# A change to a kernel

A Trainium2 kernel in Tile. Each change is traced through the code before it is run; then its result is given, and at the end why.

## The inputs

From the reference program:

~~~python
D_MODEL = 1024
BATCH = 1
SEQ = 256
DEPTH = 2
HEAD_DIM = 64
Q_BLOCK = 128
MIX_W = 256
N_BRANCH = 4
SB_HEADS = 4
NSA_HEADS = 4
NSA_GATES = 3
CMP_LEN = 32
CMP_STRIDE = 16
SEL_LEN = 64
SEL_TOPK = 16
WINDOW = 512
RET_HEADS = 4
RET_CHUNK = 128
GLA_HEADS = 4
GLA_DK = 32
GLA_DV = 64
GLA_LOWRANK = 16
GLA_TAU = 16.0
GLA_CHUNK = 64
PEER_HEADS = 8
N_KEYS = 128
N_EXPERTS = N_KEYS * N_KEYS
PEER_TOPK = 16
PEER_QDIM = 256
PEER_BLOCK = 128
DN_ALPHA = (2 * DEPTH) ** 0.25
DN_BETA = (8 * DEPTH) ** -0.25
LN_EPS = 1e-5
NEG = -1e30
IN_WIDTHS = (
    MIX_W, MIX_W, MIX_W,
    NSA_HEADS * HEAD_DIM,
    HEAD_DIM, HEAD_DIM, HEAD_DIM, HEAD_DIM, HEAD_DIM, HEAD_DIM,
    NSA_HEADS * NSA_GATES,
    MIX_W, MIX_W, MIX_W, MIX_W,
    GLA_HEADS * GLA_DK, GLA_HEADS * GLA_DK,
    GLA_HEADS * GLA_DV, GLA_HEADS * GLA_DV,
    GLA_LOWRANK,
    N_BRANCH * D_MODEL,
)
IN_TOTAL = sum(IN_WIDTHS)
kernel_name = 'hybrid_sb_nsa_ret_gla_peer_deepnorm'
def setup_inputs(seed: int = 0) -> dict:
    key = jax.random.key(seed)
    ks = jax.random.split(key, 24)
    f32 = jnp.float32
    L = DEPTH
    def nrm(k, shape, scale):
        return jax.random.normal(k, shape, f32) * scale
    return {
        'x': nrm(ks[0], (BATCH, SEQ, D_MODEL), 1.0),
        'ln_in_g': 1.0 + nrm(ks[1], (D_MODEL,), 0.02),
        'ln_in_b': nrm(ks[2], (D_MODEL,), 0.02),
        'w_in': nrm(ks[3], (L, D_MODEL, IN_TOTAL), D_MODEL ** -0.5),
        'nsa_cmp_pos': nrm(ks[4], (L, CMP_LEN, HEAD_DIM), 0.1),
        'nsa_cmp_wk': nrm(ks[5], (L, CMP_LEN * HEAD_DIM, HEAD_DIM), (CMP_LEN * HEAD_DIM) ** -0.5),
        'nsa_cmp_wv': nrm(ks[6], (L, CMP_LEN * HEAD_DIM, HEAD_DIM), (CMP_LEN * HEAD_DIM) ** -0.5),
        'ret_gn_g': 1.0 + nrm(ks[7], (L, MIX_W), 0.02),
        'ret_gn_b': nrm(ks[8], (L, MIX_W), 0.02),
        'gla_w_alpha': nrm(ks[9], (L, GLA_LOWRANK, GLA_HEADS * GLA_DK), GLA_LOWRANK ** -0.5),
        'gla_b_alpha': nrm(ks[10], (L, GLA_HEADS * GLA_DK), 0.1),
        'gla_norm_g': 1.0 + nrm(ks[11], (L, GLA_HEADS * GLA_DV), 0.02),
        'w_branch': nrm(ks[12], (L, N_BRANCH, MIX_W, D_MODEL), DN_BETA * MIX_W ** -0.5),
        'w_out': nrm(ks[13], (L, D_MODEL, D_MODEL), DN_BETA * D_MODEL ** -0.5),
        'ln1_g': 1.0 + nrm(ks[14], (L, D_MODEL), 0.02),
        'ln1_b': nrm(ks[15], (L, D_MODEL), 0.02),
        'peer_wq': nrm(ks[16], (L, D_MODEL, PEER_HEADS * PEER_QDIM), D_MODEL ** -0.5),
        'peer_keys': nrm(ks[17], (L, PEER_HEADS, 2, N_KEYS, PEER_QDIM // 2), (PEER_QDIM // 2) ** -0.5),
        'peer_u': nrm(ks[18], (L, N_EXPERTS, D_MODEL), D_MODEL ** -0.5),
        'peer_v': nrm(ks[19], (L, N_EXPERTS, D_MODEL), DN_BETA * PEER_HEADS ** -0.5),
        'ln2_g': 1.0 + nrm(ks[20], (L, D_MODEL), 0.02),
        'ln2_b': nrm(ks[21], (L, D_MODEL), 0.02),
    }
def setup_inputs(seed=0):
    import zlib
    import numpy as np
    out = dict(_drawn_inputs(seed))
    spreads = {}
    factors = {'nsa_cmp_pos': 5.289,
     'ret_gn_g': 25.381,
     'ret_gn_b': 25.373,
     'gla_w_alpha': 4.853,
     'gla_b_alpha': 8.0,
     'gla_norm_g': 24.595,
     'nsa_cmp_wk': 3.246}
    for name, (base, spread) in spreads.items():
        noise = np.random.default_rng([zlib.crc32(name.encode()), seed]).standard_normal(out[name].shape)
        drawn = base * np.exp(spread * noise) if base else spread * noise
        out[name] = jnp.asarray(drawn.astype(out[name].dtype))
    for name, factor in factors.items():
        out[name] = (out[name] * factor).astype(out[name].dtype)
    return out
~~~

## The kernel

This version passes the check below. Parts that the changes do not touch are left out, as marked.

~~~python
import math
from contextlib import ExitStack, nullcontext
import numpy as np
import concourse.bass as bass
import concourse.tile as tile
from concourse import mybir
from concourse._compat import with_exitstack
F32 = mybir.dt.float32
F32R = mybir.dt.float32r
F16 = mybir.dt.float16
I32 = mybir.dt.int32
U32 = mybir.dt.uint32
# ... lines 13 to 16 left out
P = 128
S = 256
D = 1024
ND = D // P
# ... lines 21 to 23 left out
NEG = -1e30
NB = 128
# ... lines 26 to 31 stand in the diff
    ("glat", 9 * 128), ("ones", 128),
    ("sbmask", 128), ("sbbias", 128), ("negtri", 128), ("negones", 128),
# ... lines 34 to 44 left out
def make_consts():
    c = np.zeros((P, CWID), np.float64)
    def put(name, a):
        o, w = COFF[name]
        c[: a.shape[0], o:o + w] = a.reshape(a.shape[0], w)
    i = np.arange(P)
    s_, t_ = i[:, None], i[None, :]
    strict = (s_ < t_).astype(np.float64)
    put("sbmask", strict)
    put("sbbias", np.where(strict > 0, 0.0, NEG))
    put("negtri", -(s_ >= t_).astype(np.float64))
    put("negones", -np.ones((P, P)))
    ret = np.zeros((P, 4, 256))
    for h in range(4):
        lg = math.log1p(-(2.0 ** (-5.0 - h)))
        dg = np.where(t_ >= s_, np.exp(lg * np.maximum(t_ - s_, 0)), 0.0) * 0.125
        ret[:, h, :128] = dg
        ret[:, h, 128:] = np.exp(lg * (t_ + 128 - s_)) * 0.125
    put("ret", ret)
    glat = np.zeros((P, 9, P))
    for j in range(7):
        m = 1 << j
        ref = (t_ // (2 * m)) * 2 * m + m - 1
        upper = (t_ // m) % 2 == 1
        glat[:, j] = np.where(upper, (s_ > ref) & (s_ <= t_), (s_ > t_) & (s_ <= ref)) / 16.0
    glat[:, 7] = (s_ > t_) / 16.0
    glat[:, 8] = (s_ <= t_) / 16.0
# ... lines 72 to 89 left out
    for j in range(7):
        m = 1 << j
        full = ((s_ // (2 * m)) == (t_ // (2 * m))) & ((s_ // m) % 2 == 0)
# ... lines 93 to 96 left out
def lay_out(x, ln_in_g, ln_in_b, w_in, nsa_cmp_pos, nsa_cmp_wk, nsa_cmp_wv, ret_gn_g, ret_gn_b,
            gla_w_alpha, gla_b_alpha, gla_norm_g, w_branch, w_out, ln1_g, ln1_b,
            peer_wq, peer_keys, peer_u, peer_v, ln2_g, ln2_b):
    A = lambda v: np.ascontiguousarray(np.asarray(v))
    w_in = A(w_in)
    L = w_in.shape[0]
# ... lines 103 to 108 left out
    assert len(cols) == N_T * P
    cols += r(3228, 4096)
    wt = w_in[:, :, cols].reshape(L, ND, P, N_T + 32, P).transpose(0, 3, 2, 1, 4)
    c1 = r(512, 256) + r(1932, 256)
    c2 = r(2700, 256) + r(1216, 64) + r(1344, 64) + r(1408, 12) + r(3212, 16)
    wn1 = w_in[:, :, c1].reshape(L, 4, 2, P, 512).transpose(0, 1, 3, 2, 4)
    wn2 = w_in[:, :, c2].reshape(L, 4, 2, P, 412).transpose(0, 1, 3, 2, 4)
    pos = A(nsa_cmp_pos).reshape(L, 16, 2, 64).transpose(0, 2, 3, 1).reshape(L, P, 16)
    wk = A(nsa_cmp_wk).reshape(L, 16, P, 64).transpose(0, 2, 1, 3)
    wv = A(nsa_cmp_wv).reshape(L, 16, P, 64).transpose(0, 2, 1, 3)
    chan = np.stack([A(ret_gn_g).reshape(L, 2, P), A(ret_gn_b).reshape(L, 2, P),
                     A(gla_norm_g).reshape(L, 2, P)], axis=1).transpose(0, 3, 1, 2)
    wq = A(peer_wq).reshape(L, ND, P, 16, P).transpose(0, 3, 2, 1, 4)[:, 4:]
    wq0 = A(peer_wq)[:, :, :512].reshape(L, 4, 2, P, 512).transpose(0, 1, 3, 2, 4)
    keys = A(peer_keys).transpose(0, 4, 1, 2, 3).reshape(L, P, 16, P)
    u = A(peer_u).reshape(L, NB, P, ND, P).transpose(0, 1, 4, 3, 2)
    v = A(peer_v).reshape(L, NB, P, D)
    consts, masks, small = make_consts()
    d = dict(
        x=A(x).reshape(S, D), ln_in_g=A(ln_in_g), ln_in_b=A(ln_in_b), wt=wt, wn1=wn1, wn2=wn2, pos=pos, wk=wk, wv=wv,
        chan=chan, walpha=A(gla_w_alpha), balpha=A(gla_b_alpha).reshape(L, 1, P),
        wbr=A(w_branch).reshape(L, 4, 2, P, D), wout=A(w_out).reshape(L, ND, P, D),
# ... lines 131 to 135 left out
def trunk(ctx: ExitStack, tc: tile.TileContext, a: dict, out: bass.AP):
    nc = tc.nc
    L = a["wt"].shape[0]
    mm = nc.tensor.matmul
# ... lines 140 to 143 left out
    root = ctx.enter_context(tc.tile_pool(name="root", bufs=1))
    stream = ctx.enter_context(tc.tile_pool(name="stream", bufs=3))
    psr = ctx.enter_context(tc.tile_pool(name="psr", bufs=2, space=PSUM))
    psa = ctx.enter_context(tc.tile_pool(name="psa", bufs=2, space=PSUM))
    psb = [None]
    nx = [None, None]
    def open_nx(l):
        nx[1] = ExitStack()
        nx[0] = nx[1].enter_context(tc.tile_pool(name=f"nx{l}", bufs=1, side="right", reuse_waits="tile"))
# ... lines 153 to 161 left out
    xh = root.tile([P, ND, S], F32R, name="xh")
    xl = root.tile([P, ND, S], F32R, name="xl")
    def bank(name):
        return psr.tile([P, 512], F32, tag="rot", name=name)
    def abank(name):
        return psa.tile([P, 512], F32, tag="att", name=name)
    def two(name):
        return psb[0].tile([P, 2, 512], F32, tag="two", name=name)
    def split(raw, hi, lo, pool=False):
        act(hi, raw, AF.Copy)
# ... lines 172 to 175 left out
    last_lo, last_mm, ln_end = [None], [None], [None]
    def unit(src, shape=(P, D), pool=False, where=None, raws=None):
        raw = (raws or stream).tile(list(shape), F32, tag="raw", name="raw")
        nc.sync.dma_start(raw, src)
        hi = (where or stream).tile(list(shape), F32R, tag="hi", name="hi")
        lo = (where or stream).tile(list(shape), F32R, tag="lo", name="lo")
        split(raw, hi, lo, pool)
        return hi, lo
    def ahead(src, w, pool=False, ks_=range(4)):
        return [unit(src[k2], (P, 2, w), pool and k2 > 1, nx[0] if k2 == 3 else None) for k2 in ks_]
    def rows(us, o, w, ks_=(0, 1, 2, 3), tbs=(0, 1)):
        for tb in tbs:
            sl = slice(tb * P, (tb + 1) * P)
            for k2, (hi, lo) in zip(ks_, us):
                for j in range(2):
                    k = 2 * k2 + j
                    mm(o[:, tb, :w], xh[:, k, sl], hi[:, j, :], start=k == 0, stop=False)
                    mm(o[:, tb, :w], xh[:, k, sl], lo[:, j, :], start=False, stop=False)
                    last_mm[0] = mm(o[:, tb, :w], xl[:, k, sl], hi[:, j, :], start=False, stop=k == ND - 1)
    def three(o, ah, al, bh, bl, start, stop):
        mm(o, ah, bh, start=start, stop=False)
        mm(o, ah, bl, start=False, stop=False)
        return mm(o, al, bh, start=False, stop=stop)
    def tblock(src, o, pool=False, fresh=False):
        hi, lo = unit(src, (P, ND, P), pool)
        if fresh:
            for n, (w, x_) in enumerate(((hi, xh), (lo, xh), (hi, xl))):
                for k in range(ND):
                    last_mm[0] = mm(o, w[:, k, :], x_[:, k, :], start=n == 0 and k == 0, stop=n == 2 and k == ND - 1)
            return
        for k in range(ND):
            last_mm[0] = three(o, hi[:, k, :], lo[:, k, :], xh[:, k, :], xl[:, k, :], k == 0, k == ND - 1)
    def rsqrt_eps(var, shape, tag):
        v = tiny.tile(shape, F32, tag=tag + "v", name=tag + "v")
        nc.gpsimd.tensor_scalar(v, var, EPS, None, op0=ALU.add)
        nc.gpsimd.tensor_tensor(v, v, mhalf[:, :shape[1]], op=ALU.pow)
        return v
    def layer_norm(get, src, g_src, b_src, pool, last=None):
        g = pool.tile([P, D], F32, tag="lng", name="lng", bufs=1)
        b = pool.tile([P, D], F32, tag="lnb", name="lnb", bufs=1)
        for t_, s_ in ((g, g_src), (b, b_src)):
            nc.sync.dma_start(t_, bass.AP(tensor=s_.tensor, offset=s_.offset, ap=[[0, P], [1, D]]))
        def block(tb):
            st = tiny.tile([P, 4, 6], F32, tag="lnst", name="lnst")
            with tc.issue_after(ln_end[0].ins) if tb else nullcontext():
# ... lines 221 to 227 left out
            for k in range(2):
                c = slice(k * 512, k * 512 + 512)
                xt = x_sb[:, tb, c]
                stt(xt, src[:, tb, c], mv[:, 0:1], g[:, c], op0=ALU.subtract, op1=ALU.mult)
                ln_end[0] = stt(xt, xt, rs, b[:, c], op0=ALU.mult, op1=ALU.add)
                if last is not None:
                    nc.sync.dma_start(last[tb * P:(tb + 1) * P, c], xt)
            def turn():
                with tc.issue_after(last_mm[0].ins) if last_mm[0] else nullcontext():
                    for k in range(2):
                        pt = abank("pt")
                        for i in range(4):
                            nc.tensor.transpose(pt[:, i * P:(i + 1) * P], x_sb[:, tb, (4 * k + i) * P:(4 * k + i + 1) * P], identr)
                        ptv = pt.rearrange("p (k t) -> p k t", k=4)
                        h_ = xh[:, 4 * k:4 * k + 4, tb * P:(tb + 1) * P]
                        l_ = xl[:, 4 * k:4 * k + 4, tb * P:(tb + 1) * P]
                        act(h_, ptv, AF.Copy)
                        tt(l_, ptv, h_.bitcast(F32), op=ALU.subtract)
            return turn
# ... lines 247 to 253 left out
    def natural(y, parts, first, last, tbs=(0, 1), at=None):
        for tb in tbs:
            sl = slice(tb * P, (tb + 1) * P)
            head = [(n, c0, c0 + 512) for n in range(len(parts) - 2 if last and tb == 0 else 0) for c0 in (0, 512)]
            for n, c0, c1 in head + [(n, *c) for c in PIECES[tb if last else 0] for n in range(len(head) // 2, len(parts))]:
# ... lines 259 to 263 left out
                last_mm[0] = mm(o, al[:, sl], hi[:, c0:c1], start=False, stop=last and n == len(parts) - 1, skip_group_check=True)
                if at and at[0] == (c0, n):
                    at[1]()
    def accumulators(es, name):
        py = es.enter_context(tc.tile_pool(name=name, bufs=1, space=PSUM, reuse_waits="tile"))
        return [[py.tile([P, 512], F32, name=f"y{tb}{h}") for h in range(2)] for tb in range(2)]
    def mixing(l, us, turn):
        with ExitStack() as es:
            mg = es.enter_context(tc.tile_pool(name=f"mg{l}", bufs=1, side="right"))
            mix = mg.tile([P, ND, S], F32, name="mix")
            mh = mg.tile([P, ND, S], F32R, name="mh")
            ml = mg.tile([P, ND, S], F32R, name="ml")
            eb = es.enter_context(ExitStack())
            psb[0] = eb.enter_context(tc.tile_pool(name=f"psb{l}", bufs=2, space=PSUM, reuse_waits="tile"))
            at = eb.enter_context(tc.tile_pool(name=f"at{l}", bufs=1, reuse_waits="tile"))
            tmp = eb.enter_context(tc.tile_pool(name=f"tmp{l}", bufs=1, reuse_waits="tile"))
# ... lines 280 to 329 stand in the diff
                us = [unit(a["wbr"][l, n, c]) for c in range(2)]
                if n == 2:
                    wo_us.append(unit(a["wout"][l, 0]))
                oh, ol = oT[n]
                per = 2 if n == 2 else 4
                for d0 in range(0, ND, per):
                    if n == 2:
                        o = (bank, abank)[d0 // 2 % 2]("o_p")
                    else:
                        o = two("o_p").rearrange("p r c -> p (r c)")
                    for i in range(per):
                        d = d0 + i
                        for c in range(2):
                            hi, lo = us[c]
# ... lines 344 to 347 left out
                    g_, m_ = gates[n][:, sl, :], mix[:, sl, :]
# ... lines 349 to 355 left out
                first.append(n)
            def stick_breaking():
                ob = abank("ob")
                obv = ob.rearrange("p (j t) -> p j t", j=2)
                for hb in range(2):
                    z = two("z")
                    for par in range(2):
# ... lines 363 to 368 stand in the diff
                    act(e, e, AF.Exp, scale=-1.0)
                    act(e, e, AF.Ln, bias=onec)
                    sp = tmp.tile([P, 2, 384], F32, tag="sbsp", name="sbsp")
                    stt(sp, zv, 0.0, e, op0=ALU.max, op1=ALU.add)
                    for q in (0, 256):
                        tt(sp[:, :, q:q + P], sp[:, :, q:q + P], C("sbmask")[:, None, :].to_broadcast([P, 2, P]), op=ALU.mult)
                    for par in range(2):
# ... lines 376 to 381 stand in the diff
                    act(w[:, :, P:2 * P], z[:, :, P:2 * P], AF.Exp)
                    wd = w.rearrange("p r (j t) -> p r j t", j=3)[:, :, 0::2, :]
                    act(wd, wd, AF.Exp)
                    for par in range(2):
                        rows = slice(64 * par, 64 * par + 64)
                        h = 2 * hb + par
# ... lines 388 to 393 stand in the diff
                for src, nm in ((kc0, "bk"), (vc0, "bv")):
                    b_ = at.tile([P, 16, 15], F32, name=nm)
                    sv = src.rearrange("p (b i j) -> p b i j", b=16, i=8)
                    for j in range(2):
                        rows = slice(64 * j, 64 * j + 64)
                        for i1 in range(2):
                            tt(b_[rows, 8 * i1:8 * i1 + 8, :].rearrange("p i c -> p c i"),
                               sv[rows, i1:i1 + 15, :, j],
                               pos[rows, None, 8 * i1:8 * i1 + 8].to_broadcast([64, 15, 8]), op=ALU.add)
# ... lines 403 to 415 stand in the diff
                mm(cr[:, :64], C("sel")[:15, :], vc, start=True, stop=True)
                vbd = at.tile([P, 2, P], F32, name="vbd")
# ... lines 418 to 423 stand in the diff
                nc.vector.memset(pc, 0.0)
                for tb in range(2):
                    for h in range(4):
                        base, hb = (h % 2) * 64, h // 2
                        rows = slice(base, base + 64)
# ... lines 429 to 434 stand in the diff
                       cb[:, :, par::2, :], op=ALU.add)
# ... lines 436 to 443 left out
                smv = sm.rearrange("p (b h) -> p b h", b=2)
# ... lines 445 to 459 stand in the diff
                    for tb in range(2):
                        w_ = (tb + 1) * P
                        sc = tmp.tile([P, 4, w_], F32, tag=f"w{2 * tb + 2}", name="nsc")
                        bk = two("nse")
                        bv_ = bk.rearrange("p r (j s) -> p r j s", j=2)
                        for par in range(2):
                            rows = slice(par * 64, par * 64 + 64)
                            for hb in range(2):
# ... lines 468 to 473 stand in the diff
                        for h in range(4):
                            last_exp[0] = act(sc[:, h, :], sc[:, h, :], AF.Exp, bias=mx[:, h:h + 1], accum_out=sm[:, h:h + 1])
# ... lines 476 to 486 stand in the diff
                        mm(obv[par * 64:par * 64 + 64, :, 128:256], vv(1), pT[:, 1, par::2, 128:256], start=False, stop=br == 1, skip_group_check=True)
                out_split(1, obv)
            def finish(n, og, sil_t, gi, bi):
                pt = abank("fpt")
                for tb in range(2):
                    for c in range(2):
                        nc.tensor.transpose(pt[:, (c * 2 + tb) * P:(c * 2 + tb + 1) * P], og[:, tb, c * P:(c + 1) * P], ident)
                y = tmp.tile([P, 2, S], F32, tag="fy", name="fy")
                ptv = pt.rearrange("p (c t) -> p c t", c=2)
                for c in range(2):
                    if bi is not None:
                        ts(y[:, c], ptv[:, c], chan[:, gi, c:c + 1], chan[:, bi, c:c + 1], op0=ALU.mult, op1=ALU.add)
                    else:
                        ts(y[:, c], ptv[:, c], chan[:, gi, c:c + 1], None, op0=ALU.mult)
                tt(y, y, sil_t, op=ALU.mult)
                out_split(n, y)
            def retention():
                dc = C("ret").rearrange("p (h t) -> p h t", h=4)
                o = abank("ro")
                ov = o.rearrange("p (b h d) -> p b h d", b=2, h=4)
                for hb in range(2):
                    z = two("rz")
                    for par in range(2):
# ... lines 510 to 515 stand in the diff
                    tt(w[:, :, 256:384], z[:, :, 256:384], dc[:, hs, 0:128], op=ALU.mult)
                    for par in range(2):
                        h = 2 * hb + par
                        vv = lambda sb: v1[:, sb, 256 + h * 64:256 + (h + 1) * 64]
# ... lines 520 to 525 stand in the diff
                st = tiny.tile([P, 8, 6], F32, tag="rst", name="rst")
                mv = tiny.tile([P, 8, 2], F32, tag="rmv", name="rmv")
                for g in range(8):
                    nc.vector.bn_stats(st[:, g, :], ogv[:, g, :])
                    nc.vector.bn_aggr(mv[:, g, :], st[:, g, :])
# ... lines 531 to 537 stand in the diff
                    sl = slice(tb * P, (tb + 1) * P)
                    mm(x0[:, sl], lrT[:, sl], wal, start=True, stop=False)
                    mm(x0[:, sl], C("ones")[:1, :], bal, start=False, stop=True)
                e = tmp.tile([P, S], F32, tag="gae", name="gae")
                act(e, x0[:, :S], AF.Abs)
                act(e, e, AF.Exp, scale=-1.0)
# ... lines 544 to 549 stand in the diff
                for tb in range(2):
                    sl = slice(tb * P, (tb + 1) * P)
                    f = tmp.tile([P, 8, P], F32, tag="w4", name="gf")
                    fa, fb = abank("gfa"), abank("gfb")
                    mm(fa, ls[:, tb, :], T[:, 0:4, :].rearrange("p j t -> p (j t)"), start=True, stop=True)
                    mm(fb[:, 0:384], ls[:, tb, :], T[:, 4:7, :].rearrange("p j t -> p (j t)"), start=True, stop=True)
                    mm(fb[:, 384:512], ls[:, tb, :], T[:, 7 + tb, :], start=True, stop=True)
# ... lines 557 to 562 stand in the diff
                def upper(ap, j):
                    return ap.rearrange("p (g u r) -> p g u r", u=2, r=1 << j)[:, :, 1, :]
                def level(big, c0, tb, hs, j):
                    m = 1 << j
                    for hi_, h in enumerate(hs):
                        rows = slice(32 * h, 32 * h + 32)
                        mm(big[:, hi_, c0:c0 + 64].rearrange("p (g r) -> p g r", r=m), kf[tb][rows, j, :], upper(qf[tb][rows, j, :], j),
# ... lines 570 to 575 left out
                for hp in range(2):
                    hs = (2 * hp, 2 * hp + 1)
                    for tb in range(2):
                        sl = slice(tb * P, (tb + 1) * P)
                        big = two("big")
                        for hi_, h in enumerate(hs):
# ... lines 582 to 588 stand in the diff
                    big = two("big2")
                    for tb in range(2):
                        level(big, 64 * tb, tb, hs, 6)
# ... lines 592 to 597 stand in the diff
                o = abank("go")
                ov = o.rearrange("p (b h d) -> p b h d", b=2, h=4)
                for h in range(4):
                    vv = lambda sb: v2[:, sb, h * 64:(h + 1) * 64]
# ... lines 602 to 607 stand in the diff
                nc.vector.tensor_reduce(ms, sq, axis=AX.X, op=ALU.add)
                ts(ms, ms, 1.0 / 64, None, op0=ALU.mult)
                rs = rsqrt_eps(ms, [P, 8], "gn")
# ... lines 611 to 620 stand in the diff
                w = sum(COFF[n][1] for n in GROUPS[k])
                t_ = at.tile([P, w], F32, name="cs" + k)
                nc.sync.dma_start(t_, a["consts"][:, o:o + w])
                for n in GROUPS[k]:
                    cst[n] = t_[:, COFF[n][0] - o:COFF[n][0] - o + COFF[n][1]]
            C = lambda n: cst[n]
            ident = identr
            load_consts("a")
# ... lines 629 to 638 left out
            for tb in range(2):
                nc.tensor.transpose(pl[:16, tb * P:(tb + 1) * P], v2[:, tb, 396:412], identr)
            act(lrT, pl[:16, :S], AF.Copy)
            ng = at.tile([P, 2, 12], F32, name="ng")
# ... lines 643 to 693 stand in the diff
            y = accumulators(es, f"pyo{l}")
            wo = es.enter_context(tc.tile_pool(name=f"wo{l}", bufs=ND - 1, reuse_waits="tile"))
            wr = es.enter_context(tc.tile_pool(name=f"wr{l}", bufs=4, reuse_waits="tile"))
            ln = layer_norm(*residual(y), a["ln1_g"][l], a["ln1_b"][l], mg2)
            us = wo_us + [unit(a["wout"][l, k], pool=k % 2 == 1, where=wo, raws=wr) for k in range(1, ND)]
            parts = [(mh[:, k, :], ml[:, k, :], *us[k]) for k in range(ND)]
            us = ahead(a["wq0"][l], 512)
            natural(y, parts, True, True, (0,))
            natural(y, parts, True, True, (1,), ((512, 2), ln(0)))
            return us, ln(1)
    def experts(l, us, turn, last):
        with ExitStack() as es:
            ep = es.enter_context(tc.tile_pool(name=f"ep{l}", bufs=1, reuse_waits="tile"))
# ... lines 707 to 711 left out
            def expert_act(e2, B, pool):
                o = bank("o_u")
                for i in range(2):
                    tblock(a["u"][l, 2 * e2 + i], o[:, i * S:(i + 1) * S], pool and i == 1)
                j = e2 % Q
                act(B[:, 2 * j:2 * j + 2, :], o.rearrange("p (j t) -> p j t", j=2), AF.Gelu)
            with ExitStack() as es2:
                kp = es2.enter_context(tc.tile_pool(name=f"kp{l}", bufs=1, reuse_waits="tile"))
# ... lines 720 to 722 left out
                def advance(budget):
                    with tc.issue_after(last_lo[0].ins):
                        while steps and budget > 0:
# ... lines 726 to 728 left out
                def top16(v_, i_, s_, n, tag):
# ... lines 730 to 732 left out
                    def second():
                        s2 = kp.tile([P, n], F32, tag=tag, name=tag, bufs=2)
# ... lines 735 to 738 left out
                psx = es2.enter_context(tc.tile_pool(name=f"psx{l}", bufs=1, space=PSUM, reuse_waits="tile"))
# ... lines 740 to 742 left out
                def turn_q(tb):
# ... lines 744 to 746 left out
                    act(qs[0][:, tb], pt.rearrange("p (j t) -> p j t", j=4), AF.Copy)
                def scores(g):
                    for tb in range(2):
# ... lines 750 to 753 left out
                        sc = kp.tile([P, 4, P], F32, tag="sc", name="sc", bufs=8)
                        act(sc, s_.rearrange("p (j n) -> p j n", j=4), AF.Copy)
                        for j in range(4):
                            h, p_ = (4 * g + j) // 2, j % 2
                            steps.extend(top16(tv[:, tb, h, p_, :], ti[:, tb, h, p_, :], sc[:, j, :], P, "s2"))
                rows(us[:3], o0, 512, tbs=(0,))
                turn()
                rows(us[3:], o0, 512, (3,), (0,))
                rows(us, o0, 512, tbs=(1,))
                qn = kp.tile([P, 2, 512], F32, name="qn")
                qs[0] = kp.tile([P, 2, 4, P], F32, name="q0")
                for tb in range(2):
                    act(qn[:, tb], o0[:, tb], AF.Copy)
                later = [lambda: turn_q(0), lambda: turn_q(1), lambda: scores(0)]
                for g in range(4):
                    kts[g] = kp.tile([P, 4, P], F32, tag="kt", name="kt", bufs=3)
                    nc.sync.dma_start(kts[g], a["keys"][l, :, 4 * g:4 * g + 4, :])
                    qs.setdefault(g, [])
                    for jp in range(2 if g else 0):
                        o = bank("o_q")
                        for i in range(2):
                            tblock(a["wq"][l, 4 * (g - 1) + 2 * jp + i], o[:, i * S:(i + 1) * S], i == 1)
                            if later:
                                with tc.issue_after(last_mm[0].ins):
                                    later.pop(0)()
                            advance(1.3)
                        q = kp.tile([P, 2, S], F32, tag="q", name="q", bufs=3)
                        act(q, o.rearrange("p (j t) -> p j t", j=2), AF.Copy)
                        qs[g].append(q)
                    if g:
                        later.append(lambda g=g: scores(g))
                    else:
                        nx[1].close()
                bp0 = eb.enter_context(tc.tile_pool(name=f"bp{l}", bufs=1, side="right", reuse_waits="tile"))
# ... lines 788 to 793 left out
                cv = kp.tile([P, 16, NCAND], F32, name="cv")
# ... lines 795 to 798 left out
                pos, rank, f1, f2 = full("bpf"), full("rank"), full("f1"), full("f2")
# ... lines 800 to 802 left out
                def cand(dst, src, o, a0, na, nb_):
                    return lambda: tt(dst[:, :, o:o + na * nb_].rearrange("p g (i j) -> p g i j", i=na),
                                      src[:, :, 0, a0:a0 + na, None].to_broadcast([P, 16, na, nb_]),
                                      src[:, :, 1, None, 0:nb_].to_broadcast([P, 16, na, nb_]), op=ALU.add)
                rest.append((0.8, prep))
                o = 0
                for a0, na, nb_ in ((0, 1, 16), (1, 1, 8), (2, 1, 5), (3, 1, 4), (4, 1, 3), (5, 3, 2), (8, 8, 1)):
                    rest.append((0.2, cand(cv, tvv, o, a0, na, nb_)))
                    o += na * nb_
                for g in range(16):
                    rest += top16(bv[:, g, :], bp[:, g, :], cv[:, g, :], NCAND, "c2")
# ... lines 814 to 826 left out
                    def f():
                        d = kp.tile([P, 16, 16], F32, tag="walk", name="walk", bufs=4)
                        stt(d, src, float(at_), diff, op0=ALU.is_ge, op1=ALU.mult)
                        tt(acc, acc, d, op=ALU.add)
                    return f
                def run_of(at_, n):
                    def f():
                        d = kp.tile([P, 16, 16], F32, tag="walk", name="walkr", bufs=4)
                        ts(d, pos, float(at_), float(n), op0=ALU.is_ge, op1=ALU.mult)
                        tt(rank, rank, d, op=ALU.subtract)
# ... lines 837 to 847 left out
                wide = lambda k, j: df[:, :, k, j:j + 1].to_broadcast([P, 16, 16])
# ... lines 849 to 875 left out
            ep2 = es.enter_context(tc.tile_pool(name=f"ep2{l}", bufs=1, reuse_waits="tile"))
# ... lines 877 to 901 left out
            def outputs(e2s, pool, where):
# ... lines 903 to 909 left out
                if len(e2s) > 1:
                    natural(y, parts, False, True, (0,))
                    turn = ln(0)
# ... lines 913 to 926 left out
            vq = es.enter_context(tc.tile_pool(name=f"vq{l}", bufs=4, side="right", reuse_waits="tile"))
# ... lines 928 to 930 left out
            us = None if last is not None else ahead(a["wn2"][l + 1], 412)
            return us, outputs([2 * Q - 2, 2 * Q - 1], vq, vq)
    with ExitStack() as es0:
# ... lines 934 to 940 left out
        us = ahead(a["wn2"][0], 412, True, (0,))
# ... lines 942 to 944 left out
        with tc.issue_after(ln_end[0].ins):
            turn = ln0(1)
    for l in range(L):
        us, turn = experts(l, *mixing(l, us, turn), out if l == L - 1 else None)
# ... lines 949 to 961 left out
~~~

## The check

Each version is built for the chip and then run in the instruction-level simulator with its race detector on. The run must end, and the outputs must be finite and agree with the reference within bounds. A version can fail by a data race, a semaphore race, a deadlock, NaN or inf, wrong values, a read of memory that it has not written, or a refusal by the build. The simulator fills memory that was never written with NaN and refuses most reads of bytes that still belong to an earlier tile. Tile gives a tile its slot at its first write; tiles of one tag take their slots in the order in which the code first writes them, while other ready work may be reordered; a deadlock over slots is found when the kernel is built.

## Change 1, to the kernel above

~~~diff
--- before.py
+++ after.py
@@ -26,6 +26,8 @@
 RUNS = [16, 8, 5, 4, 3, 2, 2, 2] + [1] * 8
 NCAND = sum(RUNS)
 N_T = 18
+GCUT = 2
+RATE = 1.3
 PIECES = (((0, 512), (512, 1024)), ((0, 512), (512, 768), (768, 1024)))
 GSCALE = 2.0 ** 15
 _parts = [
@@ -280,50 +282,54 @@
             late = eb.enter_context(tc.tile_pool(name=f"late{l}", bufs=1, reuse_waits="tile"))
             last_exp = [None]
             tc.keep_in_program_order(nc.scalar.preload_act_table_set("natural_log_exp_and_others"))
-            def proj_pair(b0, n, dst, scale=1.0, func=AF.Copy):
-                o = bank("o_t")
-                for j in range(n):
-                    tblock(a["wt"][l, b0 + j], o[:, j * S:(j + 1) * S])
-                act(dst, o[:, :n * S].rearrange("p (j t) -> p j t", j=n) if n > 1 else o[:, :S], func, scale=scale)
+            def proj(b0, dst, scale=1.0):
+                n = dst.shape[1] if len(dst.shape) == 3 else 1
+                o = []
+                def step(j):
+                    if j == 0:
+                        o.append(bank("o_t"))
+                    tblock(a["wt"][l, b0 + j], o[0][:, j * S:(j + 1) * S])
+                    if j == n - 1:
+                        act(dst, o[0][:, :n * S].rearrange("p (j t) -> p j t", j=n) if n > 1 else o[0][:, :S], AF.Copy, scale=scale)
+                return [lambda j=j: step(j) for j in range(n)]
             def new(name, n=2):
                 return at.tile([P, n, S] if n > 1 else [P, S], F32, name=name)
             v1 = at.tile([P, 2, 512], F32, name="v1")
             v2 = at.tile([P, 2, 412], F32, name="v2")
-            def nchunk(src, dst, w, us=None):
-                o = two("o_n")
-                if us:
-                    rows(us, o, w, tbs=(0,))
-                    turn()
-                    rows(us, o, w, tbs=(1,))
-                else:
-                    for ks_ in ((0, 1), (2, 3)):
-                        rows([unit(src[k2], (P, 2, w)) for k2 in ks_], o, w, ks_)
-                act(dst, o[:, :, :w], AF.Copy)
+            def interleave(dense, thin, rate):
+                due = 0.0
+                for d in dense:
+                    d()
+                    due += rate
+                    with tc.issue_after(last_mm[0].ins):
+                        while due >= 1 and next(thin, 0) != 0:
+                            due -= 1
+                with tc.issue_after(last_mm[0].ins):
+                    for _ in thin:
+                        pass
             def silu(raw):
                 sg = tmp.tile([P, 2, S], F32, tag="sg", name="sg")
                 with tc.issue_after(last_exp[0].ins):
                     act(sg, raw, AF.Sigmoid)
                 nc.gpsimd.tensor_tensor(raw, raw, sg, op=ALU.mult)
-            def proj(b0, n, nm, scale=1.0):
-                t_ = new(nm, n)
-                proj_pair(b0, n, t_, scale)
-                return t_
             oT = {}
             def out_split(n, src):
                 hi = late.tile([P, 2, S], F32R, tag="oh", name="oh", bufs=3)
                 lo = late.tile([P, 2, S], F32R, tag="ol", name="ol", bufs=3)
                 split(src, hi, lo)
                 oT[n] = (hi, lo)
-            gates = {}
-            def gate_blocks(n, js=range(4)):
-                if js[0] == 0:
-                    gates[n] = late.tile([P, ND, S], F32, tag="gates", name="gates", bufs=2)
-                for j in js:
-                    o = bank("o_m")
-                    for i in range(2):
-                        tblock(a["wt"][l, N_T + 8 * n + 2 * j + i], o[:, i * S:(i + 1) * S])
-                    with tc.issue_after(last_exp[0].ins):
-                        act(gates[n][:, 2 * j:2 * j + 2, :], o.rearrange("p (j t) -> p j t", j=2), AF.Sigmoid)
+            gates, ends = {}, {}
+            def gate_steps(n, func=AF.Sigmoid):
+                gates[n] = late.tile([P, ND, S], F32, tag="gates", name="gates", bufs=2)
+                o = []
+                def step(j):
+                    if j % 2 == 0:
+                        o.append(bank("o_m"))
+                    tblock(a["wt"][l, N_T + 8 * n + j], o[-1][:, (j % 2) * S:(j % 2 + 1) * S])
+                    if j % 2:
+                        with tc.issue_after(last_exp[0].ins) if func is AF.Sigmoid else nullcontext():
+                            act(gates[n][:, j - 1:j + 1, :], o[-1].rearrange("p (j t) -> p j t", j=2), func)
+                return [lambda j=j: step(j) for j in range(ND)]
             first = []
             wo_us = []
             def merge(n):
@@ -363,6 +369,7 @@
                         rows = slice(64 * par, 64 * par + 64)
                         mm(z[:, par, 0:256], sbk[rows, hb, 0:128], sbq[rows, hb, :], start=True, stop=True)
                         mm(z[:, par, 256:384], sbk[rows, hb, 128:256], sbq[rows, hb, 128:256], start=False, stop=True, skip_group_check=True)
+                    yield
                     zv = z[:, :, 0:384]
                     e = tmp.tile([P, 2, 384], F32, tag="sbe", name="sbe")
                     act(e, zv, AF.Abs)
@@ -376,6 +383,7 @@
                         mm(z[:, par, 0:256], C("negtri"), sp[:, par, 0:256], start=False, stop=False, skip_group_check=True)
                         mm(z[:, par, 128:256], C("negones"), sp[:, par, 256:384], start=False, stop=False, skip_group_check=True)
                         mm(z[:, par, 256:384], C("negtri"), sp[:, par, 256:384], start=False, stop=True, skip_group_check=True)
+                    yield
                     w = e
                     for q in (0, 256):
                         tt(w[:, :, q:q + P], z[:, :, q:q + P], C("sbbias")[:, None, :].to_broadcast([P, 2, P]), op=ALU.add)
@@ -388,6 +396,7 @@
                         vv = lambda sb: v1[:, sb, h * 64:(h + 1) * 64]
                         mm(obv[rows, hb, :], vv(0), w[:, par, 0:256], start=True, stop=False)
                         mm(obv[rows, hb, 128:256], vv(1), w[:, par, 256:384], start=False, stop=True)
+                    yield
                 out_split(0, obv)
             def nsa():
                 blk = []
@@ -403,13 +412,15 @@
                     blk.append(b_)
                 ck = abank("ck")
                 for i in range(16):
-                    mm(ck[:64, :15], wk[:, i, :], blk[0][:, i, :], start=i == 0, stop=i == 15)
+                    mm(ck[:64, :15], wkv[0][:, i, :], blk[0][:, i, :], start=i == 0, stop=i == 15)
                 kcT = at.tile([P, 15], F32, name="kcT")
+                yield
                 act(kcT[:64, :], ck[:64, :15], AF.Copy)
                 nc.sync.dma_start(kcT[64:, :], kcT[:64, :])
                 cv = abank("cv")
                 for i in range(16):
-                    mm(cv[:15, :64], blk[1][:, i, :], wv[:, i, :], start=i == 0, stop=i == 15)
+                    mm(cv[:15, :64], blk[1][:, i, :], wkv[1][:, i, :], start=i == 0, stop=i == 15)
+                yield
                 vc = at.tile([15, 64], F32, name="vc")
                 act(vc, cv[:15, :64], AF.Copy)
                 cr = abank("cr")
@@ -418,6 +429,7 @@
                 nc.vector.memset(vbd, 0.0)
                 for h in range(4):
                     act(vbd[32 * h:32 * h + 32, h // 2, (h % 2) * 64:(h % 2) * 64 + 64], cr[32 * h:32 * h + 32, :64], AF.Copy)
+                yield
                 ce = two("ce")
                 E, O = ce[:, 0, :], ce[:, 1, :]
                 pc = at.tile([P, 2, 4, 32], F32, name="pc")
@@ -429,6 +441,7 @@
                         bk = (E, O)[h % 2]
                         c0 = (tb * 2 + hb) * 16
                         mm(bk[:, c0:c0 + 15], nq[rows, hb, tb * P:(tb + 1) * P], kcT[rows, :], start=True, stop=True)
+                yield
                 cb = C("cmpb").rearrange("p (b h c) -> p b h c", b=2, h=4)
                 for par, bk in enumerate((E, O)):
                     tt(pc[:, :, par::2, 0:15], bk[:, 0:64].rearrange("p (b h c) -> p b h c", b=2, h=2)[:, :, :, 0:15],
@@ -445,15 +458,18 @@
                 tt(smv, smv, ng[:, :, 0::3], op=ALU.mult)
                 tt(smv, smv, C("anyc")[:, :, None].to_broadcast([P, 2, 4]), op=ALU.mult)
                 tt(pcv[:, :, 0:15], pcv[:, :, 0:15], sm[:, :, None].to_broadcast([P, 8, 15]), op=ALU.mult)
+                yield
                 pt = abank("cpt")
                 for tb in range(2):
                     nc.tensor.transpose(pt[:, tb * P:(tb + 1) * P], pc[:, tb].rearrange("p h c -> p (h c)"), ident)
                 pcT = at.tile([P, S], F32, name="pcT")
                 act(pcT, pt[:, :S], AF.Copy)
+                yield
                 ob = abank("nob")
                 obv = ob.rearrange("p (j t) -> p j t", j=2)
                 for hb in range(2):
                     mm(obv[:, hb, :], vbd[:, hb, :], pcT, start=hb == 0, stop=False, skip_group_check=True)
+                yield
                 nd = C("nd")
                 for br, kT in enumerate((ks, kw)):
                     pT = tmp.tile([P, 2, 4, S], F32, tag="w8", name="npT")
@@ -468,6 +484,7 @@
                                 mm(bv_[:, par, hb, 0:w_], nq[rows, hb, tb * P:(tb + 1) * P], kT[rows, 0:w_], start=True, stop=True)
                         for h in range(4):
                             stt(sc[:, h, :], nd[:, 256 - w_:], 2.0 ** (-2.0 * (h + 1)), bv_[:, h % 2, h // 2, 0:w_], op0=ALU.mult, op1=ALU.add)
+                        yield
                         mx = tiny.tile([P, 4], F32, tag="nmx", name="nmx")
                         nc.vector.tensor_reduce(mx, sc, axis=AX.X, op=ALU.max, negate=True)
                         sm = tiny.tile([P, 4], F32, tag="nsm", name="nsm")
@@ -476,11 +493,13 @@
                         nc.vector.reciprocal(sm, sm)
                         tt(sm, sm, ng[:, tb, br + 1::3], op=ALU.mult)
                         tt(sc, sc, sm[:, :, None].to_broadcast([P, 4, w_]), op=ALU.mult)
+                        yield
                         for sb in range(tb + 1):
                             bk = abank("npt")
                             for h in range(4):
                                 nc.tensor.transpose(bk[:, h * P:(h + 1) * P], sc[:, h, sb * P:(sb + 1) * P], ident)
                             act(pT[:, sb, :, tb * P:(tb + 1) * P], bk.rearrange("p (h t) -> p h t", h=4), AF.Copy)
+                    yield
                     for par in range(2):
                         vv = lambda sb: v2[:, sb, 256 + 64 * br:320 + 64 * br]
                         mm(obv[par * 64:par * 64 + 64, :, :], vv(0), pT[:, 0, par::2, :], start=False, stop=False, skip_group_check=True)
@@ -510,6 +529,7 @@
                         rows = slice(64 * par, 64 * par + 64)
                         mm(z[:, par, 0:256], rk[rows, hb, 0:128], rq[rows, hb, :], start=True, stop=True)
                         mm(z[:, par, 256:384], rk[rows, hb, 128:256], rq[rows, hb, 128:256], start=True, stop=True)
+                    yield
                     w = tmp.tile([P, 2, 384], F32, tag="sbe", name="rw")
                     hs = slice(2 * hb, 2 * hb + 2)
                     tt(w[:, :, 0:256], z[:, :, 0:256], dc[:, hs, :], op=ALU.mult)
@@ -520,6 +540,7 @@
                         mm(ov[:, 0, h, :], w[:, par, 0:128], vv(0), start=True, stop=True)
                         mm(ov[:, 1, h, :], w[:, par, 128:256], vv(0), start=True, stop=False)
                         mm(ov[:, 1, h, :], w[:, par, 256:384], vv(1), start=False, stop=True)
+                yield
                 og = tmp.tile([P, 2, 4, 64], F32, tag="og", name="og")
                 act(og, ov, AF.Copy)
                 ogv = og.rearrange("p b h d -> p (b h) d")
@@ -531,7 +552,7 @@
                 rs = rsqrt_eps(mv[:, :, 1], [P, 8], "gn")
                 tt(ogv, ogv, mv[:, :, 0:1].to_broadcast([P, 8, 64]), op=ALU.subtract)
                 tt(ogv, ogv, rs[:, :, None].to_broadcast([P, 8, 64]), op=ALU.mult)
-                return lambda: finish(2, og.rearrange("p b h d -> p b (h d)"), silr, 0, 1)
+                ends[2] = lambda: finish(2, og.rearrange("p b h d -> p b (h d)"), silr, 0, 1)
             def gla():
                 x0 = abank("ga")
                 for tb in range(2):
@@ -544,6 +565,7 @@
                 act(e, e, AF.Ln, bias=onec)
                 ls = at.tile([P, 2, P], F32, name="ls")
                 stt(ls.rearrange("p b k -> p (b k)"), x0[:, :S], 0.0, e, op0=ALU.min, op1=ALU.subtract)
+                yield
                 T = C("glat").rearrange("p (j t) -> p j t", j=9)
                 qkf = [late.tile([P, 2, 8, P], F32, tag="gates", name=nm, bufs=2) for nm in ("qf", "kf")]
                 qf, kf = ([t_[:, tb] for tb in range(2)] for t_ in qkf)
@@ -557,6 +579,7 @@
                     act(f[:, 0:4, :], fa.rearrange("p (j t) -> p j t", j=4), AF.Exp)
                     act(f[:, 4:8, :], fb.rearrange("p (j t) -> p j t", j=4), AF.Exp)
                     tt(qf[tb], f, gq[:, None, sl].to_broadcast([P, 8, P]), op=ALU.mult)
+                    yield
                     tt(kf[tb], f, gk[:, None, sl].to_broadcast([P, 8, P]), op=ALU.mult)
                 atts = [at.tile([P, 4, P], F32, name=f"att{tb}") for tb in range(2)]
                 atto = at.tile([P, 4, P], F32, name="atto")
@@ -582,7 +605,10 @@
                             rows = slice(32 * h, 32 * h + 32)
                             mm(big[:, hi_, 0:P], gk[rows, sl], gq[rows, sl], start=True, stop=True, tile_position=(32 * h, 0))
                         for j in range(6):
+                            if j == GCUT:
+                                yield
                             level(big, P + 64 * j, tb, hs, j)
+                        yield
                         tt(atts[tb][:, 2 * hp:2 * hp + 2, :], big[:, :, 0:P], ident[:, None, :].to_broadcast([P, 2, P]), op=ALU.mult)
                         for j in range(6):
                             place(big, P + 64 * j, tb, hs, j)
@@ -592,6 +618,7 @@
                     for hi_, h in enumerate(hs):
                         rows = slice(32 * h, 32 * h + 32)
                         mm(big[:, hi_, P:2 * P], kf[0][rows, 7, :], qf[1][rows, 7, :], start=True, stop=True, tile_position=(32 * h, 0))
+                    yield
                     for tb in range(2):
                         place(big, 64 * tb, tb, hs, 6)
                     act(atto[:, 2 * hp:2 * hp + 2, :], big[:, :, P:2 * P], AF.Copy)
@@ -602,6 +629,7 @@
                     mm(ov[:, 0, h, :], atts[0][:, h, :], vv(0), start=True, stop=True)
                     mm(ov[:, 1, h, :], atts[1][:, h, :], vv(1), start=True, stop=False)
                     mm(ov[:, 1, h, :], atto[:, h, :], vv(0), start=False, stop=True)
+                yield
                 sq = tmp.tile([P, 8, 64], F32, tag="w2", name="gsq")
                 act(sq, o.rearrange("p (g d) -> p g d", g=8), AF.Square)
                 ms = tiny.tile([P, 8], F32, tag="gms", name="gms")
@@ -611,10 +639,15 @@
                 og = tmp.tile([P, 2, 4, 64], F32, tag="og", name="og2")
                 tt(og.rearrange("p b h d -> p (b h) d"), o.rearrange("p (g d) -> p g d", g=8),
                    rs[:, :, None].to_broadcast([P, 8, 64]), op=ALU.mult)
-                return lambda: finish(3, og.rearrange("p b h d -> p b (h d)"), silg, 2, None)
-            nchunk(None, v2, 412, us)
-            gk = proj(0, 1, "gk")
-            gq = proj(1, 1, "gq", 32 ** -0.5)
+                ends[3] = lambda: finish(3, og.rearrange("p b h d -> p b (h d)"), silg, 2, None)
+            o_n = two("o_n")
+            rows(us, o_n, 412, tbs=(0,))
+            turn()
+            rows(us, o_n, 412, tbs=(1,))
+            act(v2, o_n[:, :, :412], AF.Copy)
+            gk, gq = new("gk", 1), new("gq", 1)
+            for f in proj(0, gk) + proj(1, gq, 32 ** -0.5):
+                f()
             cst = {}
             def load_consts(k):
                 o = COFF[GROUPS[k][0]][0]
@@ -643,51 +676,66 @@
             act(ng, v2[:, :, 384:396], AF.Exp, scale=-1.0)
             ts(ng, ng, 1.0, None, op0=ALU.add)
             nc.vector.reciprocal(ng, ng)
-            end = gla()
-            sbk = proj(2, 2, "sbk")
-            sbq = proj(4, 2, "sbq", 0.125)
-            load_consts("b")
-            nchunk(a["wn1"][l], v1, 512)
-            stick_breaking()
-            end_gla = end
-            load_consts("c")
-            wk = tmp.tile([P, 16, 64], F32, tag="w8", name="wk")
-            nc.sync.dma_start(wk, a["wk"][l])
-            wv = tmp.tile([P, 16, 64], F32, tag="w4", name="wv")
-            nc.sync.dma_start(wv, a["wv"][l])
+            sbk, sbq, nq, rk, rq, silg, silr = (new(n) for n in ("sbk", "sbq", "nq", "rk", "rq", "gr", "rg"))
+            kv, kk = new("kv", 1), new("kk", 1)
+            kc0, vc0, ks, kw = (new(n, 1) for n in ("kc0", "vc0", "ks", "kw"))
+            wkv = []
             pos = at.tile([P, 16], F32, name="pos")
-            nc.sync.dma_start(pos, a["pos"][l])
-            kv = proj(6, 1, "kv")
-            kk = proj(7, 1, "kk")
-            halves = {}
-            for nm, src, r0 in (("kc0", kv, 0), ("vc0", kv, 64), ("ks", kk, 0), ("kw", kk, 64)):
-                t_ = new(nm, 1)
-                for q in (0, 64):
-                    nc.sync.dma_start(t_[q:q + 64, :], src[r0:r0 + 64, :])
-                halves[nm] = t_
-            kc0, vc0, ks, kw = (halves[n] for n in ("kc0", "vc0", "ks", "kw"))
-            nq = proj(8, 2, "nq", 0.125)
-            nsa()
-            load_consts("d")
-            rk = proj(10, 2, "rk")
-            rq = proj(12, 2, "rq")
-            silg = proj(16, 2, "gr")
-            silr = proj(14, 2, "rg")
-            end = retention()
+            o1 = []
+            def wide(k2):
+                if k2 == 0:
+                    o1.append(two("o_n"))
+                rows([unit(a["wn1"][l, k2], (P, 2, 512))], o1[0], 512, (k2,))
+                if k2 == 3:
+                    act(v1, o1[0], AF.Copy)
+            def halves():
+                for t_, src, r0 in ((kc0, kv, 0), (vc0, kv, 64), (ks, kk, 0), (kw, kk, 64)):
+                    for q in (0, 64):
+                        nc.sync.dma_start(t_[q:q + 64, :], src[r0:r0 + 64, :])
+                load_consts("d")
+                for nm, tag in (("wk", "w8"), ("wv", "w4")):
+                    wkv.append(tmp.tile([P, 16, 64], F32, tag=tag, name=nm))
+                    nc.sync.dma_start(wkv[-1], a[nm][l])
+            def loads():
+                load_consts("b")
+                load_consts("c")
+                nc.sync.dma_start(pos, a["pos"][l])
+            def both(f, g):
+                return lambda: (f(), g())
+            dense = proj(2, sbk) + proj(4, sbq, 0.125)
+            dense[1] = both(dense[1], loads)
+            dense += [lambda k2=k2: wide(k2) for k2 in range(4)]
+            dense += proj(6, kv) + proj(7, kk)
+            dense[-1] = both(dense[-1], halves)
+            dense += proj(8, nq, 0.125) + proj(10, rk) + proj(12, rq) + proj(16, silg) + proj(14, silr)
+            def thin():
+                for f in (gla, stick_breaking, nsa, retention):
+                    yield from f()
+                    if f is gla:
+                        dense_3.extend(gate_steps(3, AF.Copy))
+            dense_3 = []
+            def all_dense():
+                yield from dense
+                assert dense_3
+                yield from dense_3
+            interleave(all_dense(), thin(), RATE)
             silu(silg)
             silu(silr)
-            gate_blocks(3)
+            with tc.issue_after(last_exp[0].ins):
+                act(gates[3], gates[3], AF.Sigmoid)
             with tc.issue_after(last_mm[0].ins):
-                end_gla()
-            gate_blocks(0)
+                ends[3]()
+            run = lambda fs: [f() for f in fs]
+            run(gate_steps(0))
             merge(3)
-            gate_blocks(1)
+            run(gate_steps(1))
             merge(0)
-            gate_blocks(2, (0, 1))
+            g2 = gate_steps(2)
+            run(g2[:4])
             with tc.issue_after(last_mm[0].ins):
-                end()
+                ends[2]()
             merge(1)
-            gate_blocks(2, (2, 3))
+            run(g2[4:])
             merge(2)
             eb.close()
             mg2 = es.enter_context(tc.tile_pool(name=f"mg2{l}", bufs=1, reuse_waits="tile"))
~~~

### Trace

1. Hunks in order.
 - Constants `GCUT = 2`, `RATE = 1.3`.
 - `proj_pair`/`nchunk`/`gate_blocks` become step lists `proj`, `gate_steps`; `interleave` is new. PSUM tag "rot", `late` tag "gates".
 - `stick_breaking`, `nsa`, `gla`, `retention` become generators. `wk`, `wv` become `wkv[0]`, `wkv[1]`, and the two ends go into `ends`.
 - The driver allocates the `at` tiles up front, builds `dense`, `thin`, `dense_3`, moves constant and weight loads, and splits gate 3 into Copy and a later Sigmoid.

2. Length of `dense`. `n = dst.shape[1] if len(dst.shape) == 3 else 1` gives 2 for [P,2,S] and 1 for [P,S]. Indices: sbk 0-1, sbq 2-3, wide 4-7, kv 8, kk 9, nq 10-11, rk 12-13, rq 14-15, silg 16-17, silr 18-19, then 20-27 from `dense_3`. The `wt` blocks 2,4,6,7,8,10,12,16,14 and scales match the removed calls.

3. Stages in `thin`. gla yields once after `ls`, twice in the factor loop, five times per `hp` (2+2+1), and once after `go`: 1+2+10+1 = 14. stick_breaking: 6. nsa: 7 + 2×5 = 17. retention: 3. Total 40. The pace after n dense steps is about floor(1.3n): 1, 2, 3, 5, 6, 7, 9, 10, ... A bare `yield` gives None, and `None != 0` is true, so `due` falls by one. An exhausted generator gives 0 and stops the loop. Rounding of 1.3 sums moves a stage by one place at most.

4. Does each thin stage trace after the writes of its inputs? Stages 1-14 (gla) use `lrT`, `gk`, `gq`, `v2`, all written before `interleave`, and constants that the old code read before group "b" was loaded. Stage 15 starts stick_breaking at n = 12; sbk and sbq ended at index 3. `v1` is read first at stage 18 or so (n ≥ 13), and its `act(v1, o1[0], AF.Copy)` is at index 7. Stage 21 starts nsa at n = 17: kc0, vc0 and `wkv` came at index 9, `pos` and groups "b", "c" at index 1. `nq` is read at stage 24 (n = 19), written by index 11. Retention starts near stage 38, past n = 28, with rk, rq and group "d" written. No name is read before its writer.

5. `assert dense_3`: does it hold? The extension runs when gla ends, in the 15th `next`. That is after n = 12 (15.6), and the assertion is reached only after index 19. It holds with room to spare.

6. Tag "gates", two slots. `qkf` takes both; `gates[3]` is called after gla has been traced to its end and first written at index 21. Its slot waits for the last qf/kf reader, in gla. Their `issue_after(last_mm[0].ins)` edges lead only to earlier dense matmuls, so those edges give no way back to gate 3. Next: gate 0 in the other slot, gate 1 after `merge(3)`, gate 2 after `merge(0)`. `g2 = gate_steps(2)` allocates before `merge(1)`, needing only gate 0's slot. The order closes.

7. Tag "two", two slots of two banks. `o_n` for v2 ends with its copy. Stage 4 opens a `big`; index 4 opens `o1` while that `big` is live, so both slots are used. Stage 6 first finishes `place` on the old `big`, then opens the next. So one `big` at a time lives beside `o1`. Should a `big` have to wait for `o1`, the rest of `o1` needs only stream tiles and `xh`/`xl`; no dense matmul waits on a thin one. `o1` is freed at index 7. Of the later users, z, ce, nse and rz live one at a time.

8. Tags in `tmp`, one slot each. "w4": `gf` at stages 2 and 3, then `wv` at index 9 (stages up to about 11 traced), then `nsc` for tb 1 after `cv` has read wv. "w8": wk, then `npT` after `ck`. `wv` moves ahead of gla's last stages; printed gla uses "w2" for `gsq` there, which is not shared. The body of `place` is left out, so whether it takes a tile cannot be said.

9. Tag "og". gla's `og2` is read by `ends[3]()`, traced after retention's `og` is written: is this a cycle? Retention's `act(og, ov, AF.Copy)` must wait for the transposes in `ends[3]`. Those need an "att" slot: `ro` holds one, and `nob` frees the other through `out_split(1, obv)`, which precedes. They need `last_mm` (dense_3, in "rot" banks), and the multiply needs `silg` through silu, whose edge goes to `last_exp` in nsa. None waits on retention's tail; only `ends[2]` does, and that comes after. The wait resolves. `out_split` order is 0, 1, 3, 2 over three "oh" slots; the fourth waits for `merge(3)`, traced before `ends[2]`.

10. Tag "att" elsewhere. `ga`, then `gfa`+`gfb`, then `go`; `ob` is held over six stages with no other abank inside; `ck`, `cv`, `cr`, `cpt` run in turn; `nob` is held with one `npt` at a time. Never three at once.

11. Accumulation bits. The Trainium skill's PSUM page says a first matmul clears the bits of its bank and quadrants only. Dense work between stages writes "rot" banks or `o1`, apart from z, `ob`, `nob` and `big`. `rows(..., o1[0], 512, (k2,))` has `start=k == 0` only at k2 = 0 and `stop` at k = 7, per tb in its own bank. So the group survives the split into four steps, with thin matmuls between.

12. Gate 3: `act(gates[n]..., func)` copies fp32 logits, and `act(gates[3], gates[3], AF.Sigmoid)` covers all of [P,8,S] before `merge(3)`. Elementwise in place on SBUF is legal. `last_exp[0]` is set by nsa before silu or any Sigmoid step reads it. Gates 0 to 2 use j = 0..7 in pairs, the same columns as `2 * j + i`; `g2[:4]` is the old (0, 1).

13. Python scoping: `rows` is local inside the generators and the outer function in `wide`; `both` binds the old `dense[1]`, `dense[-1]` eagerly; the lambdas bind `j=j`, `k2=k2`. The `with` blocks open and close around `next`, never across a yield. Space: the same tile names, shapes and tags as before, so no growth.

14. Weighing: no fault was found. The riskiest access is retention's `og` over gla's `og2` in one slot, closed by the `ends[3]()` call and the free "att" slot; next is the early `wv` in "w4", closed by `gf` being first written at stages 2 and 3. What remains is a slot cycle hidden in the left-out `place`. The forecast is a pass.

Verdict before the run: it passes the check (chance of passing: 79 in 100).

### Result

The version passed the check.

## Why change 1 passed

A near version deadlocked:

~~~text
DeadlockException: Deadlock detected!
Tile gf_429 (needed by I-435, InstActivation from kernel.py::579) is waiting for a slot of tag 'w4' of pool 'tmp0' (bufs=1); all of that tag's slots are held by wv_345.
Tile gfa_471 (needed by I-473, InstMatmult from kernel.py::576) is waiting for a slot of tag 'att' of pool 'psa' (bufs=2); all of that tag's slots are held by gfa_430, gfb_431.
Tile o_m_1450 (needed by I-1457, InstMatmult from kernel.py::198) is waiting for a slot of tag 'rot' of pool 'psr' (bufs=2); all of that tag's slots are held by o_m_1276, o_m_1352.
[cut]
~~~

From that version to this one:

~~~diff
--- before.py
+++ after.py
@@ -413,5 +413,5 @@
                 ck = abank("ck")
                 for i in range(16):
-                    mm(ck[:64, :15], wk[:, i, :], blk[0][:, i, :], start=i == 0, stop=i == 15)
+                    mm(ck[:64, :15], wkv[0][:, i, :], blk[0][:, i, :], start=i == 0, stop=i == 15)
                 kcT = at.tile([P, 15], F32, name="kcT")
                 yield
@@ -420,5 +420,5 @@
                 cv = abank("cv")
                 for i in range(16):
-                    mm(cv[:15, :64], blk[1][:, i, :], wv[:, i, :], start=i == 0, stop=i == 15)
+                    mm(cv[:15, :64], blk[1][:, i, :], wkv[1][:, i, :], start=i == 0, stop=i == 15)
                 yield
                 vc = at.tile([15, 64], F32, name="vc")
@@ -680,6 +680,5 @@
             kv, kk = new("kv", 1), new("kk", 1)
             kc0, vc0, ks, kw = (new(n, 1) for n in ("kc0", "vc0", "ks", "kw"))
-            wk = tmp.tile([P, 16, 64], F32, tag="w8", name="wk")
-            wv = tmp.tile([P, 16, 64], F32, tag="w4", name="wv")
+            wkv = []
             pos = at.tile([P, 16], F32, name="pos")
             o1 = []
@@ -695,9 +694,10 @@
                         nc.sync.dma_start(t_[q:q + 64, :], src[r0:r0 + 64, :])
                 load_consts("d")
+                for nm, tag in (("wk", "w8"), ("wv", "w4")):
+                    wkv.append(tmp.tile([P, 16, 64], F32, tag=tag, name=nm))
+                    nc.sync.dma_start(wkv[-1], a[nm][l])
             def loads():
                 load_consts("b")
                 load_consts("c")
-                nc.sync.dma_start(wk, a["wk"][l])
-                nc.sync.dma_start(wv, a["wv"][l])
                 nc.sync.dma_start(pos, a["pos"][l])
             def both(f, g):
~~~

Tag "w4" of `tmp` has one slot, shared by gla's `gf`, the weight tile `wv` and nsa's `nsc` for tb 1. By the stated rule, a slot goes to tiles of one tag in the order in which the code first writes them; the near run's message shows the effect.

In this version `wv` is first written by the DMA in `halves`, attached to dense index 9. By then 11 thin stages are traced. `gf` was first written at stages 2 and 3 and last read at stage 4, in `tt(kf[tb], f, ...)`. So `gf` takes the slot first and gives it up with nothing from nsa needed.

In the near version that DMA stood in `loads`, attached to index 1, when only stage 1 was traced. `wv_345` then held the slot before `gf_429`. Its reader is the `cv` matmul of nsa, which needs an "att" bank. Both banks were held by `gfa_430` and `gfb_431`, which the two Exps into `gf` (I-435 is the first) must empty first. The cycle closes; the message names these holders, and the link through `cv` is read from the code. The wait of `o_m_1450` in "rot" is likely a consequence.

Issuing the DMA of `wv` in `halves` moves its first write behind `gf`.

On a chip. No chip run of this version is shown, and a pass in the simulator leaves that open.

The trace in hindsight. The forecast was right. Step 8 decided it: `gf` at stages 2 and 3, `wv` at index 9 with 11 stages traced (9 × 1.3 = 11.7). That is the ordering whose reverse deadlocked the near version, though step 14 ranked it second behind `og`.

Three slips, none of which changes the forecast. Step 4 has "stage 18 or so (n ≥ 13)" for the first read of `v1`. The 17th stage holds those matmuls, and it is traced after n = 14; `v1` was written at index 7, so the finding stands. Step 7's "no dense matmul waits on a thin one" holds for the rest of `o1`, after its first write, but not for gate 3: from index 24 on its matmuls need "rot" banks that the Copies into `gates[3]` must empty, and those Copies wait for gla's readers of qf or kf. Step 8 calls "w2" not shared, which is true only against `wv`: nsa's `nsc` for tb 0 takes the same tag, later than `gsq`.

The pass settles the slot doubts over "og", "two" and `place` for this build. Step 8 left `place` open because its body is not printed.

To carry over. When weight loads are hoisted into an interleaved schedule, list every user of each one-slot tag in the order of first writes, and check that no tile whose late reader waits for an earlier stage's work gets in ahead of that stage's tile.
